# A change to a kernel

A Trainium2 kernel in Tile. Each change is traced through the code before it is run; then its result is given, and at the end why.

## The inputs

From the reference program:

~~~python
D_MODEL = 2048
BATCH = 1
SEQ = 256
DEPTH = 1
A_HEADS = 8
A_HEAD_DIM = 128
A_WIDTH = A_HEADS * A_HEAD_DIM
MOBA_BLOCK = 256
MOBA_TOPK = 3
MOBA_QBLOCK = 64
R_HEADS = 4
R_QK_DIM = 256
R_V_DIM = 512
R_QK_WIDTH = R_HEADS * R_QK_DIM
R_V_WIDTH = R_HEADS * R_V_DIM
R_CHUNK = 256
_FF_RAW = -(-8 * D_MODEL // 3)
D_FF = -(-_FF_RAW // 256) * 256
EPS = 1e-6
SEQ_ALIGN = 256
GLA_HEADS = 4
GLA_DK = 128
GLA_DV = 256
GLA_RANK = 16
GLA_TAU = 16.0
GLA_CHUNK = 64
DIFF_HEADS = 4
DIFF_DQK = 128
DIFF_DV = 2 * DIFF_DQK
Q_BLOCK = 128
D_FF_2 = 5632
CONV_W = 3
GLA_QK = GLA_HEADS * GLA_DK
GLA_V = GLA_HEADS * GLA_DV
DIFF_QK = DIFF_HEADS * 2 * DIFF_DQK
DIFF_V = DIFF_HEADS * DIFF_DV
MIX_WIDTH = GLA_V + DIFF_V
IN_SPLITS = (GLA_QK, GLA_QK, GLA_V, GLA_V, GLA_RANK, DIFF_QK, DIFF_QK, DIFF_V)
IN_COLS = sum(IN_SPLITS)
_drawn_inputs = setup_inputs
def setup_inputs(seed=0):
    out = dict(first_inputs(seed))
    for name, value in second_inputs(seed + 1).items():
        if name != "x":
            out[name + "_2"] = value
    return out
def setup_inputs(seed=0):
    import zlib
    import numpy as np
    out = dict(_drawn_inputs(seed))
    spreads = {}
    factors = {'q_norm': 8.0, 'k_norm': 8.0, 'b_alpha_2': 3.052, 'lambda_q1_2': 8.0, 'conv_b_2': 5.383}
    for name, (base, spread) in spreads.items():
        noise = np.random.default_rng([zlib.crc32(name.encode()), seed]).standard_normal(out[name].shape)
        drawn = base * np.exp(spread * noise) if base else spread * noise
        out[name] = __import__('jax').numpy.asarray(drawn.astype(out[name].dtype))
    for name, factor in factors.items():
        out[name] = (out[name] * factor).astype(out[name].dtype)
    return out
~~~

## The kernel

This version passes the check below.

~~~python
import math
from collections import deque
from contextlib import ExitStack
import numpy as np
import concourse.bass as bass
import concourse.tile as tile
from concourse import bacc, mybir
from concourse.bass_utils import run_bass_kernel_spmd
F32 = mybir.dt.float32
F32R = mybir.dt.float32r
AF = mybir.ActivationFunctionType
ALU = mybir.AluOpType
AX = mybir.AxisListType
P = 128
S = 256
D = 2048
KT = D // P
EPS = 1e-6
FF = 5632
NHF = FF // P // 2
A_HEADS = 8
R_HEADS = 4
G_HEADS = 4
D_HEADS = 4
LEVELS = (1, 2, 4, 8, 16, 32, 64)
NEG = -1.0e30
SC128 = 128 ** -0.5
SLOTS = 15
LEAD_DMA = 5
LEAD_SPLIT = 2
RAW_BUFS = 4
PART_BUFS = 4
ACC_BUFS = 4
class Sched:
    def __init__(self, nc, wpool, blocks):
        self.nc, self.wp, self.blocks = nc, wpool, blocks
        self.n_dma = self.n_split = self.pos = 0
        self.raw, self.parts = {}, {}
        self.now = 0
        self.timed = deque()
        self.work = (deque(), deque())
        self.pre, self.post = [], []
        self.ended = deque()
    def later(self, n, fn):
        self.timed.append((self.now + n, fn))
    @staticmethod
    def cuts(block, n):
        return [slice(0, n)] if block else [slice(0, n // 2), slice(n // 2, n)]
    def load(self, upto):
        while self.n_dma <= min(upto, len(self.blocks) - 1):
            src = self.blocks[self.n_dma]
            n = src.shape[1]
            raw = self.wp.tile([P, 1024], F32, name="wraw", tag="wraw", bufs=RAW_BUFS)
            for c in self.cuts(self.n_dma, n):
                self.nc.sync.dma_start(raw[:, c], src[:, c])
                if self.n_dma == 0:
                    self.between()
            self.raw[self.n_dma] = raw
            self.n_dma += 1
    def split(self, upto):
        nc = self.nc
        while self.n_split <= min(upto, len(self.blocks) - 1):
            n = self.blocks[self.n_split].shape[1]
            raw = self.raw.pop(self.n_split)
            hi = self.wp.tile([P, 1024], F32R, name="whi", tag="whi", bufs=PART_BUFS)
            lo = self.wp.tile([P, 1024], F32R, name="wlo", tag="wlo", bufs=PART_BUFS)
            for c in self.cuts(self.n_split, n):
                nc.scalar.activation(hi[:, c], raw[:, c], AF.Copy)
                nc.vector.tensor_tensor(lo[:, c], raw[:, c], hi[:, c].bitcast(F32), op=ALU.subtract)
                if self.n_split == 0:
                    self.between()
            self.parts[self.n_split] = (hi, lo)
            self.n_split += 1
    def advance(self, g):
        where = next(g, None)
        if where == "pre":
            self.pre.append(g)
        elif where == "post":
            self.post.append(g)
    def take(self, n=1):
        pre, self.pre = self.pre, []
        for g in pre:
            self.advance(g)
        last = self.pos + n - 1
        self.load(last + LEAD_DMA)
        self.split(self.pos + LEAD_SPLIT)
        post, self.post = self.post, []
        for g in post:
            self.advance(g)
        got = [self.parts.pop(self.pos + i) for i in range(n)]
        self.pos += n
        return got
    def end(self, cond, fn, *args):
        self.ended.append((cond, fn, args))
    def drain(self, most=0):
        while self.ended:
            cond, fn, args = self.ended[0]
            if not cond():
                if len(self.ended) <= most:
                    return
                if not self.step():
                    assert self.timed
                    self.run_timed()
                continue
            self.ended.popleft()
            g = fn(*args)
            if g is not None:
                self.advance(g)
    def run_timed(self):
        self.now += 1
        due = [f for n, f in self.timed if n <= self.now]
        self.timed = deque((n, f) for n, f in self.timed if n > self.now)
        for f in due:
            f()
    def tick(self):
        self.run_timed()
        self.step()
    def step(self):
        some = False
        for w in self.work:
            while w:
                try:
                    next(w[0])
                    some = True
                    break
                except StopIteration:
                    w.popleft()
        return some
    def flush(self):
        self.drain()
        while self.timed or self.pre or self.post:
            for g in [*self.pre, *self.post]:
                (self.pre if g in self.pre else self.post).remove(g)
                self.advance(g)
            self.run_timed()
def body(ctx, tc, A, outT):
    nc = tc.nc
    cst = ctx.enter_context(tc.tile_pool(name="cst", bufs=1))
    big = ctx.enter_context(tc.tile_pool(name="big", bufs=SLOTS))
    wpool = ctx.enter_context(tc.tile_pool(name="wpool", bufs=1))
    tmp = ctx.enter_context(tc.tile_pool(name="tmp", bufs=1))
    ps = ctx.enter_context(tc.tile_pool(name="ps", bufs=1, space=bass.MemoryType.PSUM))
    ctx.enter_context(tc.manual_schedule())
    def slot(shape, dt=F32, name="slot"):
        return big.tile(shape, dt, name=name, tag="T8", bufs=SLOTS)
    def t256(name):
        return tmp.tile([P, S], F32, name=name, tag="u", bufs=9)
    def t384(name):
        return tmp.tile([P, 384], F32, name=name, tag="v", bufs=5)
    def t512(name):
        return tmp.tile([P, 512], F32, name=name, tag="w", bufs=3)
    def small(n, name, bufs=2):
        return tmp.tile([P, n], F32, name=name, tag=name, bufs=bufs)
    def mtile():
        return ps.tile([P, 512], F32, name="m", tag="m", bufs=3)
    def const(name, queue=nc.gpsimd):
        src = A[name]
        t = cst.tile(list(src.shape), F32, name="c_" + name, tag="c_" + name)
        queue.dma_start(t, src)
        return t
    def copy(out, in_, scale=None):
        if scale is None:
            nc.scalar.activation(out, in_, AF.Copy)
        else:
            nc.scalar.activation(out, in_, AF.Identity, scale=scale)
    def tt(out, a, b, op):
        nc.vector.tensor_tensor(out, a, b, op=op)
    def stt(out, a, s, b, op0, op1):
        nc.vector.scalar_tensor_tensor(out, a, s, b, op0=op0, op1=op1)
    def halves(dst, src, scale=None):
        copy(dst[:, 0], src, scale)
        hi = dst[:, 0].bitcast(F32)
        if scale is None:
            tt(dst[:, 1], src, hi, ALU.subtract)
        else:
            stt(dst[:, 1], src, scale, hi, ALU.mult, ALU.subtract)
    def total(out, acc):
        t = tmp.tile([P, S], F32, name="t", tag="t", bufs=3)
        copy(t, acc[:, S:])
        tt(out, acc[:, :S], t, ALU.add)
    xin = [slot([P, 8, S], name="xin") for _ in range(2)]
    g_mix = const("norm_mix", nc.scalar)
    ident = const("ident")
    relm = const("relm")
    gains = {n: const(n) for n in ("norm_ffn", "attn_pre_norm_2", "attn_post_norm_2",
                                   "ffn_pre_norm_2", "ffn_post_norm_2", "gla_norm_2", "diff_norm_2",
                                   "qk_norm", "lams", "conv_w_2", "conv_b_2")}
    ones = cst.tile([P, P], F32, name="ones")
    nc.vector.memset(ones, 1.0)
    warm = cst.tile([P, 1], F32, name="warm")
    nc.scalar.activation(warm, ones[:, 0:1], AF.Square)
    neghalf = cst.tile([P, 32], F32, name="neghalf")
    nc.vector.memset(neghalf, -0.5)
    arow = [cst.tile([P, S + 2], F32, name=f"arow{i}", tag=f"arow{i}") for i in range(2)]
    for a in arow:
        nc.vector.memset(a[:, :2], 0.0)
    tasks = []
    def yes():
        return True
    def T(arr, f, nk, rhs, evac, when=yes, order=None):
        ks = order or [list(range(k, min(k + 8, nk))) for k in range(0, nk, 8)]
        tasks.append(("T", [arr[f, :, c[0] * P:(c[-1] + 1) * P] for c in ks], ks, rhs, [evac], when))
    def pair(arr, fs, nk, rhs, evacs, when=yes):
        ks = [list(range(k, min(k + 8, nk))) for k in range(0, nk, 8)]
        tasks.append(("T", [arr[f, :, c[0] * P:(c[-1] + 1) * P] for c in ks for f in fs], ks, rhs, evacs, when))
    def V(arr, g, lhs, evac):
        tasks.append(("V", [arr[g, c].rearrange("p a b -> p (a b)") for c in range(KT // 2)], None, lhs, evac, yes))
    def C(fn):
        tasks.append(("C", [], None, None, fn, yes))
    st = {}
    class Norm:
        def __init__(self, name, n, dim):
            self.name, self.n, self.dim, self.i = name, n, dim, 0
            self.ready = False
        def feed(self, src):
            if self.i == 0:
                self.acc = tmp.tile([P, S], F32, name="nacc", tag="nacc", bufs=1)
                nc.scalar.activation(self.acc, src, AF.Square)
            else:
                sq = tmp.tile([P, S], F32, name="sq", tag="sq", bufs=3)
                nc.scalar.activation(sq, src, AF.Square)
            self.i += 1
            last = self.i == self.n
            if self.i > 1:
                yield "pre"
                tt(self.acc, self.acc, sq, ALU.add)
            if last:
                q.later(1, lambda: self.close(self.acc))
        def close(self, total, wait=2):
            m = mtile()
            for k in range(2):
                nc.tensor.matmul(m[:, k:k + 1], total[:, k * P:(k + 1) * P], ones[:, 0:1], start=True, stop=True)
            ms = small(2, "ms")
            nc.vector.tensor_scalar(ms, m[:, :2], 1.0 / self.dim, EPS, op0=ALU.mult, op1=ALU.add)
            self.r = cst.tile([P, 2], F32, name="r_" + self.name)
            nc.gpsimd.tensor_tensor(self.r, ms, neghalf[:, :2], op=ALU.pow)
            q.later(wait, self.spread)
        def spread(self):
            m = bcast(self.r)
            self.bc_ps = m[:, :S]
            self.bc = tmp.tile([P, S], F32, name="rbc", tag="rbc", bufs=2)
            copy(self.bc, m[:, :S])
            self.ready = True
    nx, n1, n2, nm, n3, nf = [Norm(n, KT, D) for n in ("x", "x1", "x2", "m", "x3", "f")]
    def row_rstd(sqs, dim, out2):
        m = mtile()
        for i, sq in enumerate(sqs):
            for k in range(2):
                nc.tensor.matmul(m[:, k:k + 1], sq[:, k * P:(k + 1) * P], ones[:, 0:1],
                                 start=(i == 0 and k == 0), stop=(i == len(sqs) - 1), skip_group_check=True)
        ms = small(2, "ms")
        nc.vector.tensor_scalar(ms, m[:, :2], 1.0 / dim, EPS, op0=ALU.mult, op1=ALU.add)
        nc.gpsimd.tensor_tensor(out2, ms, neghalf[:, :2], op=ALU.pow)
    def bcast(col2):
        m = mtile()
        for k in range(2):
            nc.tensor.transpose(m[:, k * P:(k + 1) * P], col2[:, k:k + 1].to_broadcast([P, P]), ident)
        return m
    def new_hx(key):
        st[key] = [None] * 4
    def hx_part(key, f):
        if st[key][f // 4] is None:
            st[key][f // 4] = slot([P, 4, 2, S], F32R, name=key)
        return st[key][f // 4][:, f % 4]
    def rhs_of(key):
        return lambda k: st[key][k // 4][:, k % 4]
    hx1 = rhs_of("hx1")
    def alloc(key, shape, n=None, dt=F32):
        def fn():
            st[key] = slot(shape, dt, name=key) if n is None else [slot(shape, dt, name=key) for _ in range(n)]
        C(fn)
    st["qks"] = None
    def qk_evac(key, f, base):
        def evac(acc):
            y = st[key][:, f]
            total(y, acc)
            yield "post"
            sq = tmp.tile([P, S], F32, name="sq", tag="sq", bufs=3)
            nc.scalar.activation(sq, y, AF.Square)
            def stats():
                if st["qks"] is None:
                    st["qks"] = mtile()
                for k in range(2):
                    c = base + 2 * f + k
                    nc.tensor.matmul(st["qks"][:, c:c + 1], sq[:, k * P:(k + 1) * P], ones[:, 0:1],
                                     start=True, stop=True)
            q.later(1, stats)
        return evac
    def raw_evac(key, f):
        return lambda acc: total(st[key][:, f], acc)
    alloc("qa", [P, 8, S])
    alloc("ka", [P, 8, S])
    for f in range(8):
        T(A["w_qa"], f, KT, hx1, qk_evac("qa", f, 0))
    for f in range(8):
        T(A["w_ka"], f, KT, hx1, qk_evac("ka", f, 16))
    def attention():
        yield
        yield
        r = nx.r
        r2 = small(2, "r2")
        tt(r2, r, r, ALU.mult)
        f32t = small(32, "qkf", 1)
        ms = small(32, "qkm", 1)
        tt(ms.rearrange("p (a b) -> p a b", b=2), st["qks"][:, :32].rearrange("p (a b) -> p a b", b=2),
           r2[:, None, :].to_broadcast([P, 16, 2]), ALU.mult)
        nc.vector.tensor_scalar(ms, ms, 1.0 / 128, EPS, op0=ALU.mult, op1=ALU.add)
        nc.gpsimd.tensor_tensor(f32t, ms, neghalf, op=ALU.pow)
        gqk = small(1, "gqk", 1)
        stt(gqk, gains["qk_norm"][:, 0:1], SC128, gains["qk_norm"][:, 1:2], ALU.mult, ALU.mult)
        yield
        yield
        tt(f32t.rearrange("p (a b) -> p a b", b=2), f32t.rearrange("p (a b) -> p a b", b=2),
           r[:, None, :].to_broadcast([P, 16, 2]), ALU.mult)
        yield
        st["oa"] = [slot([P, 4, 2, S], F32R, name="oa") for _ in range(2)]
        for h in range(A_HEADS):
            m = bcast(f32t[:, 16 + 2 * h:18 + 2 * h])
            kh = t256("kh")
            stt(kh, st["ka"][:, h], gqk, m[:, :S], ALU.mult, ALU.mult)
            yield
            pexp = yield from softmax_rows(st["qa"][:, h], kh, f32t[:, 2 * h:2 * h + 2], -(2.0 ** -(h + 1)))
            p, rs = pexp
            nc.vector.tensor_scalar(p[:, :P], p[:, :P], rs[:, 0:1], None, op0=ALU.mult)
            nc.vector.tensor_scalar(p[:, P:], p[:, P:], rs[:, 1:2], None, op0=ALU.mult)
            yield
            pt = transpose_rows(p)
            while ("va", h // 4) not in st:
                yield
            yield
            m = mtile()
            va = st["va"]
            nc.tensor.matmul(m[:, :S], va[:, 0, h * P:(h + 1) * P], pt[:, :S], start=True, stop=False)
            nc.tensor.matmul(m[:, P:S], va[:, 1, h * P:(h + 1) * P], pt[:, S:], start=False, stop=True)
            halves(st["oa"][h // 4][:, h % 4], m[:, :S])
            yield
    def softmax_rows(qT, kT, fq, slope, scale2=None):
        m = mtile()
        nc.tensor.matmul(m[:, :P], qT[:, :P], kT[:, :P], start=True, stop=True)
        nc.tensor.matmul(m[:, P:384], qT[:, P:], kT, start=True, stop=True)
        s = t384("s")
        copy(s[:, :P], m[:, :P], fq[:, 0:1])
        copy(s[:, P:], m[:, P:384], fq[:, 1:2])
        stt(s, relm, slope, s, ALU.mult, ALU.add)
        nmx = small(2, "nmx")
        nc.vector.tensor_reduce(nmx[:, 0:1], s[:, :P], axis=AX.X, op=ALU.max, negate=True)
        nc.vector.tensor_reduce(nmx[:, 1:2], s[:, P:], axis=AX.X, op=ALU.max, negate=True)
        yield
        sums = small(2, "sums", 4)
        nc.scalar.activation(s[:, :P], s[:, :P], AF.Exp, bias=nmx[:, 0:1], accum_out=sums[:, 0:1])
        nc.scalar.activation(s[:, P:], s[:, P:], AF.Exp, bias=nmx[:, 1:2], accum_out=sums[:, 1:2])
        rs = small(2, "rs", 4)
        nc.vector.reciprocal(rs, sums)
        return s, rs
    def transpose_rows(p):
        m = mtile()
        nc.tensor.transpose(m[:, :P], p[:, :P], ident)
        nc.tensor.transpose(m[:, P:S], p[:, P:S], ident)
        nc.tensor.transpose(m[:, S:384], p[:, S:384], ident)
        pt = t384("pt")
        copy(pt, m[:, :384])
        return pt
    C(lambda: q.work[0].append(attention()))
    alloc("va", [P, 2, 1024])
    def v_evac(key, g, norm):
        def evac(accs):
            for k in range(2):
                copy(st[key][:, k, g * 512:(g + 1) * 512], accs[k], norm.r[:, k:k + 1])
            yield "pre"
            yield "pre"
            st[(key, g)] = True
        return evac
    for g in range(2):
        V(A["w_va"], g, hx1, v_evac("va", g, nx))
    alloc("qr", [P, 8, S])
    alloc("kr", [P, 8, S])
    for f in range(8):
        T(A["w_qr"], f, KT, hx1, raw_evac("qr", f))
    for f in range(8):
        T(A["w_kr"], f, KT, hx1, raw_evac("kr", f))
    def vr_evac(g):
        def evac(accs):
            if g % 2 == 0:
                st[f"vr{g // 2}"] = slot([P, 2, 2, 512], name="vr")
            dst = st[f"vr{g // 2}"][:, g % 2]
            for k in range(2):
                sm = small(1, "vsum", 4)
                nc.scalar.activation(dst[:, k], accs[k], AF.Identity, scale=nx.r[:, k:k + 1], accum_out=sm)
                mean = small(1, "vmean", 4)
                nc.vector.tensor_scalar(mean, sm, 1.0 / 512, None, op0=ALU.mult)
                nc.vector.tensor_scalar(dst[:, k], dst[:, k], mean, None, op0=ALU.subtract)
            yield "pre"
            yield "pre"
            st[("vr", g)] = True
        return evac
    def retention():
        dec = slot([P, R_HEADS, 384], name="decay")
        nc.gpsimd.dma_start(dec, A["decay"])
        st["z"] = [None, None]
        r = nx.r
        for h in range(R_HEADS):
            rdec = t384("rdec")
            nc.gpsimd.tensor_tensor(rdec[:, :S], dec[:, h, :S], nx.bc, op=ALU.mult)
            nc.gpsimd.tensor_tensor(rdec[:, S:], dec[:, h, S:], nx.bc[:, P:], op=ALU.mult)
            if h % 2 == 0:
                st["z"][h // 2] = slot([P, 8, S], name="z")
            z = st["z"][h // 2][:, (h % 2) * 4:(h % 2) * 4 + 4]
            yield
            m = mtile()
            qr, kr = st["qr"], st["kr"]
            for c in range(2):
                nc.tensor.matmul(m[:, :S], kr[:, 2 * h + c, :P], qr[:, 2 * h + c, :], start=(c == 0), stop=(c == 1))
            for c in range(2):
                nc.tensor.matmul(m[:, S:384], kr[:, 2 * h + c, P:], qr[:, 2 * h + c, P:],
                                 start=(c == 0), stop=(c == 1))
            it = t384("it")
            stt(it[:, :S], m[:, :S], r[:, 0:1], rdec[:, :S], ALU.mult, ALU.mult)
            stt(it[:, S:], m[:, S:384], r[:, 1:2], rdec[:, S:], ALU.mult, ALU.mult)
            yield
            while ("vr", h) not in st:
                yield
            v = st[f"vr{h // 2}"][:, h % 2]
            sqs = []
            for e2 in range(2):
                m = mtile()
                for e in range(2):
                    c = (2 * e2 + e) * P
                    nc.tensor.matmul(m[:, e * S:(e + 1) * S], v[:, 0, c:c + P], it[:, :S], start=True, stop=False)
                    nc.tensor.matmul(m[:, e * S + P:(e + 1) * S], v[:, 1, c:c + P], it[:, S:], start=False, stop=True)
                copy(z[:, 2 * e2:2 * e2 + 2].rearrange("p a b -> p (a b)"), m)
                sq = t512("sq2")
                nc.scalar.activation(sq, m, AF.Square)
                sqs += [sq[:, :S], sq[:, S:]]
                yield
            rstd = small(2, "rstd")
            row_rstd(sqs, 512, rstd)
            yield
            yield
            m = bcast(rstd)
            tt(z, z, m[:, None, :S].to_broadcast([P, 4, S]), ALU.mult)
            st[("z", h)] = True
            yield
    C(lambda: q.work[0].append(retention()))
    for g in range(4):
        V(A["w_vr"], g, hx1, vr_evac(g))
    def gated(dst_key, z_of, f, n, by_tanh=False):
        def evac(acc):
            g = t256("g")
            total(g, acc)
            tt(g, g, n.bc, ALU.mult)
            yield "post"
            if by_tanh:
                sg = t256("sg")
                nc.scalar.activation(sg, g, AF.Tanh, scale=0.5)
                yield "pre"
                stt(g, sg, 1.0, g, ALU.add, ALU.mult)
                stt(g, g, 0.5, z_of(f), ALU.mult, ALU.mult)
            else:
                nc.scalar.activation(g, g, AF.Silu)
                yield "pre"
                tt(g, g, z_of(f), ALU.mult)
            yield "post"
            if f % 4 == 0:
                st.setdefault(dst_key, []).append(slot([P, 4, 2, S], F32R, name=dst_key))
            halves(st[dst_key][f // 4][:, f % 4], g)
        return evac
    for f in range(16):
        T(A["w_gr"], f, KT, hx1, gated("orr", lambda f: st["z"][f // 8][:, f % 8], f, nx),
          when=lambda h=f // 4: ("z", h) in st)
    def gate_evac(key, func, n):
        def evac(acc):
            g = t256("g")
            total(g, acc)
            tt(g, g, n.bc, ALU.mult)
            yield "post"
            nc.scalar.activation(g, g, func)
            st[key] = g
        return evac
    def attn_out(f):
        def evac(acc):
            y = t256("ma")
            total(y, acc)
            tt(y, y, st.pop(("sa", f)), ALU.mult)
            st[("ma", f)] = y
        return evac
    def ret_out(f):
        def evac(acc):
            y = t256("g")
            total(y, acc)
            tt(y, y, st.pop(("sr", f)), ALU.mult)
            tt(y, y, st.pop(("ma", f)), ALU.add)
            yield "post"
            if f % 4 == 0:
                st.setdefault("mg", []).append(slot([P, 4, 2, S], F32R, name="mg"))
            halves(st["mg"][f // 4][:, f % 4], y)
        return evac
    for f in range(16):
        T(A["w_ga"], f, KT, hx1, gate_evac(("sa", f), AF.Sigmoid, nx))
        T(A["w_gret"], f, KT, hx1, gate_evac(("sr", f), AF.Sigmoid, nx))
        T(A["w_oa"], f, 8, rhs_of("oa"), attn_out(f))
        T(A["w_or"], f, KT, rhs_of("orr"), ret_out(f))
    def load_x(f):
        def fn():
            if f < KT:
                xr = t256("xr")
                nc.gpsimd.dma_start(xr, A["x"][:, f])
                st[("xr", f)] = xr
        return fn
    def wout_evac(f):
        def evac(acc):
            if f == 0:
                st["x1"] = [slot([P, 8, S], name="x1") for _ in range(2)]
                new_hx("hx2")
            y = st["x1"][f // 8][:, f % 8]
            total(y, acc)
            tt(y, y, st.pop(("xr", f)), ALU.add)
            yield "post"
            halves(hx_part("hx2", f), y, gains["norm_ffn"][:, f:f + 1])
            yield from n1.feed(y)
        return evac
    C(load_x(0))
    C(load_x(1))
    for f in range(16):
        C(load_x(f + 2))
        T(A["w_out"], f, KT, rhs_of("mg"), wout_evac(f))
    def act_part(f):
        if f % 4 == 0:
            st["act"].append(slot([P, 4, 2, S], F32R, name="act"))
        return st["act"][f // 4][:, f % 4]
    def ffn_u(n, f):
        def evac(acc):
            u = t256("g")
            total(u, acc)
            tt(u, u, n.bc, ALU.mult)
            while ("gate", f) not in st:
                yield "pre"
            tt(u, u, st.pop(("gate", f)), ALU.mult)
            yield "post"
            halves(act_part(f), u)
        return evac
    def reset_act():
        st["act"] = []
    def x1_add(half, f):
        def evac(acc):
            y = st["x1"][f // 8][:, f % 8]
            u = t256("g")
            total(u, acc)
            tt(y, y, u, ALU.add)
            if half == 1:
                yield "post"
                if f == 0:
                    new_hx("hx3")
                halves(hx_part("hx3", f), y, gains["attn_pre_norm_2"][:, f:f + 1])
                yield from n2.feed(y)
        return evac
    for half in range(2):
        C(reset_act)
        for f in range(NHF):
            T(A["w_f1"], half * NHF + f, KT, rhs_of("hx2"), gate_evac(("gate", f), AF.Silu, n1),
              when=lambda: n1.ready)
            T(A["w_f1"], 2 * NHF + half * NHF + f, KT, rhs_of("hx2"), ffn_u(n1, f), when=lambda: n1.ready)
        for f in range(16):
            T(A["w_f1o"][half], f, NHF, rhs_of("act"), x1_add(half, f))
    hx3 = rhs_of("hx3")
    def scaled_evac(key, f, n):
        def evac(acc):
            y = st[key][:, f]
            total(y, acc)
            tt(y, y, n.bc, ALU.mult)
        return evac
    def ga_evac(acc):
        g = t256("gaT")
        total(g, acc)
        tt(g, g, n2.bc, ALU.mult)
        nc.vector.memset(g[32:33, :], 1.0)
        st["gaT"] = g
        q.work[0].append(gla_scores())
    def gla_scores():
        lmr = slot([P, 12, P], name="lmr")
        nc.gpsimd.dma_start(lmr, A["lm"])
        mk = slot([P, 12, P], name="mk")
        nc.gpsimd.dma_start(mk[:, :8], A["mk"])
        up = mk[:, 8:].rearrange("p a b -> p (a b)")
        nc.gpsimd.dma_start(up, A["w_alpha_up_2"])
        yield
        lm = slot([P, 12, P], F32R, name="lm")
        copy(lm, lmr)
        la = slot([P, 2, 2, 512], F32R, name="la")
        z = [t512("z") for _ in range(2)]
        e = slot([P, 2, 512], name="e")
        for k in range(2):
            m = mtile()
            nc.tensor.matmul(m, st["gaT"][:, k * P:(k + 1) * P], up, start=True, stop=True)
            copy(z[k], m)
            nc.scalar.activation(e[:, k], m, AF.Abs)
            yield
        nc.scalar.activation(e, e, AF.Exp, scale=-1.0)
        yield
        yield
        nc.scalar.activation(e, e, AF.Ln, bias=ones[:, 0:1])
        yield
        yield
        for k in range(2):
            stt(z[k], z[k], 0.0, e[:, k], ALU.min, ALU.subtract)
            yield
            copy(la[:, 0, k], z[k])
            tt(la[:, 1, k], z[k], la[:, 0, k].bitcast(F32), ALU.subtract)
            yield
        st["sct"] = slot([P, G_HEADS, 384], name="sct")
        while "gqk_done" not in st:
            yield
        for h in range(G_HEADS):
            qT, kT = st["gqk"][:, h], st["gqk"][:, 4 + h]
            hs = slice(h * P, (h + 1) * P)
            E = slot([P, 8, S], name="E")
            for c in range(2):
                for k in range(2):
                    m = mtile()
                    mv = lm[:, (4 * (k + 1) if c else 0):(4 * (k + 1) if c else 0) + 4].rearrange("p a b -> p (a b)")
                    nc.tensor.matmul(m, la[:, 0, k, hs], mv, start=True, stop=False)
                    nc.tensor.matmul(m, la[:, 1, k, hs], mv, start=False, stop=True)
                    nc.scalar.activation(E[:, 4 * c:4 * c + 4, k * P:(k + 1) * P],
                                         m.rearrange("p (a b) -> p a b", b=P), AF.Exp)
                yield
            prev = None
            for lev in range(len(LEVELS) + 3):
                if lev == 0:
                    cur = (qT, kT)
                elif lev <= len(LEVELS):
                    ql, kl = t256("Ql"), t256("Kl")
                    nc.gpsimd.tensor_tensor(kl, E[:, lev - 1], kT, op=ALU.mult)
                    tt(ql, E[:, lev - 1], qT, ALU.mult)
                    cur = (ql, kl)
                elif lev == len(LEVELS) + 1:
                    ql = t256("Ql")
                    tt(ql[:, :P], E[:, 7, :P], kT[:, :P], ALU.mult)
                    tt(ql[:, P:], E[:, 7, P:], qT[:, P:], ALU.mult)
                    cur = (ql, None)
                if prev is not None:
                    m = mtile()
                    if prev[1] is None:
                        nc.tensor.matmul(m[:, :P], prev[0][:, :P], prev[0][:, P:], start=True, stop=True)
                        nc.scalar.activation(st["sct"][:, h, P:S], m[:, :P], AF.Copy, scale=SC128)
                    else:
                        for k in range(2):
                            ks = slice(k * P, (k + 1) * P)
                            nc.tensor.matmul(m[:, ks], prev[1][:, ks], prev[0][:, ks], start=True, stop=True)
                        mv = m[:, :S].rearrange("p (a b) -> p a b", a=2)
                        mask = mk[:, lev - 1][:, None, :].to_broadcast([P, 2, P])
                        dst = st["sct"][:, h, :].rearrange("p (a b) -> p a b", b=P)[:, 0:3:2]
                        if lev == 1:
                            tt(dst, mv, mask, ALU.mult)
                        else:
                            x = t256("Ex")
                            xv = x.rearrange("p (a b) -> p a b", a=2)
                            tt(xv, mv, mask, ALU.mult)
                            tt(dst, dst, xv, ALU.add)
                prev = cur
                yield
    T(A["w_ga2"], 0, KT, hx3, ga_evac, when=lambda: n2.ready)
    alloc("gqk", [P, 8, S])
    for f in range(8):
        T(A["w_gqk"], f, KT, hx3, scaled_evac("gqk", f, n2))
    def gqk_done():
        st["gqk_done"] = True
    C(gqk_done)
    alloc("dq", [P, 8, S])
    for f in range(8):
        T(A["w_dq"], f, KT, hx3, raw_evac("dq", f))
    alloc("dk", [P, 8, S])
    for f in range(8):
        T(A["w_dk"], f, KT, hx3, scaled_evac("dk", f, n2))
    def diff():
        pr = small(2, "lamp", 1)
        tt(pr, gains["lams"][:, 0:2], gains["lams"][:, 2:4], ALU.mult)
        yield
        m = mtile()
        nc.tensor.matmul(m[:, :2], ones, pr, start=True, stop=True)
        le = small(2, "lame", 1)
        nc.scalar.activation(le, m[:, :2], AF.Exp)
        nlam = small(1, "nlam", 1)
        lam0 = 0.8 - 0.6 * math.exp(0.0)
        stt(nlam, le[:, 1:2], -lam0, le[:, 0:1], ALU.add, ALU.subtract)
        rsc = small(2, "rsc", 1)
        nc.vector.tensor_scalar(rsc, n2.r, SC128, None, op0=ALU.mult)
        dg = small(2, "dg", 1)
        nc.vector.tensor_scalar(dg, gains["diff_norm_2"], 1.0 - lam0, None, op0=ALU.mult)
        st["ob"] = []
        yield
        for h in range(D_HEADS):
            slope = -(2.0 ** (-8.0 * (h + 1) / D_HEADS))
            pp = []
            for c in range(2):
                pp.append((yield from softmax_rows(st["dq"][:, 2 * h + c], st["dk"][:, 2 * h + c], rsc, slope)))
                yield
            (p1, rs1), (p2, rs2) = pp
            nc.vector.tensor_scalar(rs2, rs2, nlam, None, op0=ALU.mult)
            for sl, k in ((slice(0, P), 0), (slice(P, 384), 1)):
                nc.vector.tensor_scalar(p1[:, sl], p1[:, sl], rs1[:, k:k + 1], None, op0=ALU.mult)
                stt(p1[:, sl], p2[:, sl], rs2[:, k:k + 1], p1[:, sl], ALU.mult, ALU.add)
            yield
            pt = transpose_rows(p1)
            yield
            while ("dv", h // 2) not in st:
                yield
            dv = st["dv"]
            m = mtile()
            for e in range(2):
                c = h * 256 + e * P
                nc.tensor.matmul(m[:, e * S:(e + 1) * S], dv[:, 0, c:c + P], pt[:, :S], start=True, stop=False)
                nc.tensor.matmul(m[:, e * S + P:(e + 1) * S], dv[:, 1, c:c + P], pt[:, S:], start=False, stop=True)
            o = t512("o2").rearrange("p (a b) -> p a b", a=2)
            copy(o.rearrange("p a b -> p (a b)"), m)
            sq = t512("sq2")
            nc.scalar.activation(sq, m, AF.Square)
            yield
            rstd = small(2, "rstd")
            row_rstd([sq[:, :S], sq[:, S:]], 256, rstd)
            yield
            yield
            m = bcast(rstd)
            if h % 2 == 0:
                st["ob"].append(slot([P, 4, 2, S], F32R, name="ob"))
            for e in range(2):
                stt(o[:, e], o[:, e], dg[:, e:e + 1], m[:, :S], ALU.mult, ALU.mult)
                f = 2 * h + e
                halves(st["ob"][f // 4][:, f % 4], o[:, e])
            yield
        st["ob_done"] = True
    def gla_out():
        st["og"] = slot([P, 8, S], name="og")
        for h in range(G_HEADS):
            while ("gv", h // 2) not in st:
                yield
            gv, sct = st["gv"], st["sct"]
            m = mtile()
            for e in range(2):
                c = h * 256 + e * P
                nc.tensor.matmul(m[:, e * S:(e + 1) * S], gv[:, 0, c:c + P], sct[:, h, :S], start=True, stop=False)
                nc.tensor.matmul(m[:, e * S + P:(e + 1) * S], gv[:, 1, c:c + P], sct[:, h, S:], start=False, stop=True)
            o = st["og"][:, 2 * h:2 * h + 2]
            copy(o.rearrange("p a b -> p (a b)"), m)
            sq = t512("sq2")
            nc.scalar.activation(sq, m, AF.Square)
            yield
            rstd = small(2, "rstd")
            row_rstd([sq[:, :S], sq[:, S:]], 256, rstd)
            yield
            yield
            m = bcast(rstd)
            for e in range(2):
                stt(o[:, e], o[:, e], gains["gla_norm_2"][:, e:e + 1], m[:, :S], ALU.mult, ALU.mult)
            st[("og", h)] = True
            yield
    C(lambda: q.work[1].append(diff()))
    alloc("dv", [P, 2, 1024])
    for g in range(2):
        V(A["w_dv"], g, hx3, v_evac("dv", g, n2))
    alloc("gv", [P, 2, 1024])
    C(lambda: q.work[0].append(gla_out()))
    for g in range(2):
        V(A["w_gv"], g, hx3, v_evac("gv", g, n2))
    for f in range(8):
        T(A["w_gg"], f, KT, hx3, gated("og_hl", lambda f: st["og"][:, f], f, n2, by_tanh=True),
          when=lambda h=f // 2: ("og", h) in st)
    def all_mixed():
        q.drain()
        while "ob_done" not in st:
            assert q.step()
    C(all_mixed)
    def mix_rhs(k):
        return st["og_hl"][k // 4][:, k % 4] if k < 8 else st["ob"][k // 4 - 2][:, k % 4]
    def wo2_evac(f):
        def evac(acc):
            if f == 0:
                st["mm"] = [slot([P, 8, S], name="mm") for _ in range(2)]
            y = st["mm"][f // 8][:, f % 8]
            total(y, acc)
            yield "post"
            yield from nm.feed(y)
            yield "post"
            copy(y, y, gains["attn_post_norm_2"][:, f:f + 1])
        return evac
    for f in range(16):
        T(A["w_o_2"], f, KT, mix_rhs, wo2_evac(f), order=[list(range(8, 16)), list(range(8))])
    def post_mix():
        q.flush()
        q.load(q.pos + LEAD_DMA)
        new_hx("hx4")
        st["sq4"] = []
        st["make"] = make_hx4()
        st["made"] = 0
    def make_hx4():
        for i in range(18):
            if i < 16:
                y = st["mm"][i // 8][:, i % 8]
                x = st["x1"][i // 8][:, i % 8]
                tt(y, y, nm.bc_ps, ALU.mult)
                nc.gpsimd.tensor_tensor(x, x, y, op=ALU.add)
            if i in (4, 6):
                q.split(q.pos + i // 2 - 2)
            if i in (9, 13, 17):
                square4((i - 9) // 4)
            if i >= 2:
                f = i - 2
                halves(hx_part("hx4", f), st["x1"][f // 8][:, f % 8], gains["ffn_pre_norm_2"][:, f:f + 1])
                st["made"] = f + 1
                if f == 15:
                    q.work[0].append(stats4())
                yield
    def hx4(k):
        while st["made"] < min(k + 3, 16):
            next(st["make"], None)
        return st["hx4"][k // 4][:, k % 4]
    def square4(i):
        st["sq4"].append(slot([P, 4, S], name="sq4"))
        nc.scalar.activation(st["sq4"][i], st["x1"][i // 2][:, (i % 2) * 4:(i % 2) * 4 + 4], AF.Square)
    def stats4():
        a, b = st["sq4"][:2]
        tt(a, a, b, ALU.add)
        square4(3)
        yield
        c, d = st["sq4"][2:]
        tt(c, c, d, ALU.add)
        tt(a, a, c, ALU.add)
        tt(a[:, :2], a[:, :2], a[:, 2:4], ALU.add)
        tt(a[:, 0], a[:, 0], a[:, 1], ALU.add)
        yield
        n3.close(a[:, 0], 1)
    C(post_mix)
    cw, cb = gains["conv_w_2"], gains["conv_b_2"]
    def conv_a(f, i):
        def evac(acc):
            a = arow[i % 2]
            y = a[:, 2:]
            total(y, acc)
            tt(y, y, n3.bc, ALU.mult)
            yield "post"
            c = t256("g")
            nc.scalar.activation(c, y, AF.Identity, scale=cw[:, 2, f:f + 1], bias=cb[:, f:f + 1])
            stt(c, a[:, 1:S + 1], cw[:, 1, f:f + 1], c, ALU.mult, ALU.add)
            stt(c, a[:, 0:S], cw[:, 0, f:f + 1], c, ALU.mult, ALU.add)
            yield "post"
            nc.scalar.activation(c, c, AF.Gelu_apprx_tanh)
            st[("gate", i)] = c
        return evac
    def f_out(half, f):
        def evac(acc):
            if half == 0:
                if f == 0:
                    st["ff"] = [slot([P, 8, S], name="ff") for _ in range(2)]
                total(st["ff"][f // 8][:, f % 8], acc)
            else:
                y = st["ff"][f // 8][:, f % 8]
                u = t256("g")
                total(u, acc)
                tt(y, y, u, ALU.add)
                yield "post"
                yield from nf.feed(y)
                copy(y, y, gains["ffn_post_norm_2"][:, f:f + 1])
        return evac
    for half in range(2):
        C(reset_act)
        fs = list(range(NHF))
        if half == 0:
            pair(A["w_f2"], (0, 2 * NHF), KT, hx4, [conv_a(0, 0), ffn_u(n3, 0)], when=lambda: n3.ready)
            fs = fs[1:]
        for f in fs:
            T(A["w_f2"], half * NHF + f, KT, rhs_of("hx4"), conv_a(half * NHF + f, f), when=lambda: n3.ready)
            T(A["w_f2"], 2 * NHF + half * NHF + f, KT, rhs_of("hx4"), ffn_u(n3, f), when=lambda: n3.ready)
        for f in range(16):
            T(A["w_f2o"][half], f, NHF, rhs_of("act"), f_out(half, f))
    def finish():
        q.flush()
        for f in range(16):
            y = st["ff"][f // 8][:, f % 8]
            x = st["x1"][f // 8][:, f % 8]
            tt(y, y, nf.bc_ps, ALU.mult)
            if f % 3:
                nc.gpsimd.tensor_tensor(y, y, x, op=ALU.add)
            else:
                tt(y, y, x, ALU.add)
            if f % 2 == 1:
                nc.sync.dma_start(outT[:, f - 1:f + 1], st["ff"][f // 8][:, f % 8 - 1:f % 8 + 1])
    C(finish)
    blocks = [b for t in tasks for b in t[1]]
    q = Sched(nc, wpool, blocks)
    new_hx("hx1")
    loads = iter((range(0, 2), range(2, 6), range(6, 8), range(8, 12), range(12, 16)))
    hxs = iter(range(16))
    def load_x1():
        r = next(loads)
        nc.sync.dma_start(xin[r[0] // 8][:, r[0] % 8:r[-1] % 8 + 1], A["x"][:, r[0]:r[-1] + 1])
    def split_x(n):
        for f in [next(hxs) for _ in range(n)]:
            halves(hx_part("hx1", f), xin[f // 8][:, f % 8], g_mix[:, f:f + 1])
    q.between = load_x1
    q.load(0)
    load_x1()
    load_x1()
    q.load(1)
    load_x1()
    q.load(LEAD_DMA - 1)
    q.between = lambda: split_x(3)
    split_x(2)
    q.split(0)
    q.split(1)
    split_x(8)
    def x_stats():
        yield
        for i in range(4):
            v = xin[i // 2][:, (i % 2) * 4:(i % 2) * 4 + 4]
            nc.scalar.activation(v, v, AF.Square)
            yield
        a, b = xin
        tt(a, a, b, ALU.add)
        yield
        tt(a[:, :4], a[:, :4], a[:, 4:], ALU.add)
        yield
        tt(a[:, :2], a[:, :2], a[:, 2:4], ALU.add)
        tt(a[:, 0], a[:, 0], a[:, 1], ALU.add)
        yield
        nx.close(a[:, 0])
    q.work[0].append(x_stats())
    def acc_tile():
        return ps.tile([P, 512], F32, name="acc", tag="acc", bufs=ACC_BUFS)
    for kind, blks, ks, src, evac, when in tasks:
        if kind == "C":
            evac()
        elif kind == "T":
            q.drain(ACC_BUFS - len(evac))
            accs = [acc_tile() for _ in evac]
            first, last = ks[0][0], ks[-1][-1]
            for chunk in ks:
                src(chunk[0])
                parts = q.take(len(evac))
                for i, k in enumerate(chunk):
                    x = src(k)
                    w = slice(i * P, (i + 1) * P)
                    for acc, (hi, lo) in zip(accs, parts):
                        nc.tensor.matmul(acc, hi[:, w], x.rearrange("p a b -> p (a b)"),
                                         start=(k == first), stop=False, skip_group_check=True)
                        nc.tensor.matmul(acc[:, S:], lo[:, w], x[:, 0],
                                         start=False, stop=(k == last), skip_group_check=True)
                if chunk is ks[-1]:
                    for e, acc in zip(evac, accs):
                        q.end(when, e, acc)
                q.drain(ACC_BUFS)
                q.tick()
        else:
            q.drain(ACC_BUFS - 2)
            accs = [acc_tile() for _ in range(2)]
            for n in range(len(blks)):
                (hi, lo), = q.take()
                for k in range(2):
                    for i in range(2):
                        x = src(2 * n + i)[:, :, k * P:(k + 1) * P]
                        w = slice(i * 512, (i + 1) * 512)
                        b, e = n == 0 and i == 0, n == len(blks) - 1 and i == 1
                        nc.tensor.matmul(accs[k], x[:, 0], hi[:, w], start=b, stop=False)
                        nc.tensor.matmul(accs[k], x[:, 1], hi[:, w], start=False, stop=False)
                        nc.tensor.matmul(accs[k], x[:, 0], lo[:, w], start=False, stop=e)
                if n == len(blks) - 1:
                    q.end(when, evac, accs)
                q.drain(ACC_BUFS)
                q.tick()
    assert not any(q.work) and not q.timed and not q.pre and not q.post
def _consts():
    i = np.arange(S)
    rel = i[:, None] - i[None, :]
    relm = np.where(rel >= 0, rel, -NEG).astype(np.float32)
    relm = np.concatenate([relm[:P, :P], relm[P:]], axis=1)
    decay = np.zeros((P, R_HEADS, 384), np.float32)
    for h in range(R_HEADS):
        lg = math.log(1.0 - 2.0 ** (-5.0 - h))
        d = np.where(rel >= 0, np.exp(lg * np.maximum(rel, 0)), 0.0) * 256 ** -0.5
        decay[:, h, :S] = d.T[:P]
        decay[:, h, S:] = d.T[P:, P:]
    t = np.arange(P)
    lm = np.zeros((P, 12, P), np.float32)
    mk = np.zeros((P, 8, P), np.float32)
    mk[:, 0] = np.eye(P) * SC128
    for n, L in enumerate(LEVELS):
        blk = t // L
        odd = blk % 2 == 1
        start, end = blk * L, blk * L + L - 1
        for c in range(P):
            if odd[c]:
                lm[start[c]:c + 1, n, c] = 1.0 / 16
            else:
                lm[c + 1:end[c] + 1, n, c] = 1.0 / 16
        mk[:, n + 1] = ((blk[None, :] == blk[:, None] + 1) & odd[None, :]) * SC128
    lm[:, 7] = (t[:, None] > t[None, :]) / 16.0
    lm[:, 8:11] = lm[:, 4:7]
    lm[:, 11] = (t[:, None] <= t[None, :]) / 16.0
    return {"ident": np.eye(P, dtype=np.float32), "relm": relm, "decay": decay, "lm": lm, "mk": mk}
def _tblk(w):
    k, f = w.shape
    return np.ascontiguousarray(w.reshape(k // P, P, f // P, P).transpose(2, 1, 0, 3).reshape(f // P, P, k))
def _vblk(w):
    k, f = w.shape
    return np.ascontiguousarray(w.reshape(k // (2 * P), 2, P, f // 512, 512).transpose(3, 0, 2, 1, 4))
def _cols(g):
    return np.ascontiguousarray(g.reshape(-1, P).T)
def _layout(a):
    r = _consts()
    r["x"] = np.ascontiguousarray(a["x"][0].T.reshape(KT, P, S).transpose(1, 0, 2))
    w = a["w_in"][0]
    o = np.cumsum([0, 1024, 1024, 1024, 1024, 1024, 2048, 2048, 2048, 2048])
    for i, (n, f) in enumerate((("w_qa", _tblk), ("w_ka", _tblk), ("w_va", _vblk), ("w_qr", _tblk), ("w_kr", _tblk),
                                ("w_vr", _vblk), ("w_gr", _tblk), ("w_ga", _tblk), ("w_gret", _tblk))):
        r[n] = f(w[:, o[i]:o[i + 1]])
    r["w_oa"] = _tblk(a["w_o_attn"][0])
    r["w_or"] = _tblk(a["w_o_ret"][0])
    r["w_out"] = _tblk(a["w_out"][0])
    r["w_f1"] = _tblk(a["w_ffn_in"][0])
    r["w_f1o"] = np.stack([_tblk(m) for m in np.split(a["w_ffn_out"][0], 2)])
    w = a["w_in_2"][0]
    o = np.cumsum([0, 512, 512, 1024, 1024, 16, 1024, 1024, 1024])
    r["w_gqk"] = _tblk(w[:, :o[2]])
    for i, n, f in ((2, "w_gv", _vblk), (3, "w_gg", _tblk), (5, "w_dq", _tblk), (6, "w_dk", _tblk), (7, "w_dv", _vblk)):
        r[n] = f(w[:, o[i]:o[i + 1]])
    ga = np.zeros((D, P), np.float32)
    ga[:, :16] = w[:, o[4]:o[5]]
    r["w_ga2"] = _tblk(ga)
    up = np.zeros((P, 512), np.float32)
    up[:16] = a["w_alpha_up_2"][0]
    up[32] = a["b_alpha_2"][0]
    r["w_alpha_up_2"] = up
    r["w_o_2"] = _tblk(a["w_o_2"][0])
    r["w_f2"] = _tblk(a["w_ffn_in_2"][0])
    r["w_f2o"] = np.stack([_tblk(m) for m in np.split(a["w_ffn_out_2"][0], 2)])
    for n in ("norm_mix", "norm_ffn", "attn_pre_norm_2", "attn_post_norm_2", "ffn_pre_norm_2", "ffn_post_norm_2",
              "gla_norm_2", "diff_norm_2", "conv_b_2"):
        r[n] = _cols(a[n][0])
    r["conv_w_2"] = np.ascontiguousarray(a["conv_w_2"][0].reshape(3, FF // P, P).transpose(2, 0, 1))
    r["qk_norm"] = np.stack([a["q_norm"][0], a["k_norm"][0]], axis=1)
    r["lams"] = np.stack([a[n][0] for n in ("lambda_q1_2", "lambda_q2_2", "lambda_k1_2", "lambda_k2_2")], axis=1)
    return r
def kernel(**inputs):
    arrays = _layout({n: np.asarray(v) for n, v in inputs.items()})
    nc = bacc.Bacc("TRN2", target_bir_lowering=False, num_devices=1)
    aps = {n: nc.dram_tensor("in_" + n, v.shape, F32, kind="ExternalInput").ap() for n, v in arrays.items()}
    out = nc.dram_tensor("out", (P, KT, S), F32, kind="ExternalOutput").ap()
    with tile.TileContext(nc) as tc, ExitStack() as ctx:
        body(ctx, tc, aps, out)
    r = run_bass_kernel_spmd(nc, [{"in_" + n: v for n, v in arrays.items()}], core_ids=[0])
    got = r.results[0]["out"]
    return np.ascontiguousarray(got.transpose(2, 1, 0).reshape(1, S, D))
~~~

## The check

Each version is built for the chip and then run in the instruction-level simulator with its race detector on. The run must end, and the outputs must be finite and agree with the reference within bounds. A version can fail by a data race, a semaphore race, a deadlock, NaN or inf, wrong values, a read of memory that it has not written, or a refusal by the build. The simulator fills memory that was never written with NaN and refuses most reads of bytes that still belong to an earlier tile. Tile gives a tile its slot at its first write; tiles of one tag take their slots in the order in which the code first writes them, while other ready work may be reordered; a deadlock over slots is found when the kernel is built.

## Change 1, to the kernel above

~~~diff
--- before.py
+++ after.py
@@ -153,10 +153,14 @@
         return tmp.tile([P, n], F32, name=name, tag=name, bufs=bufs)
     def mtile():
         return ps.tile([P, 512], F32, name="m", tag="m", bufs=3)
-    def const(name, queue=nc.gpsimd):
+    late = []
+    def const(name, queue=None):
         src = A[name]
         t = cst.tile(list(src.shape), F32, name="c_" + name, tag="c_" + name)
-        queue.dma_start(t, src)
+        if queue is None:
+            late.append((t, src))
+        else:
+            queue.dma_start(t, src)
         return t
     def copy(out, in_, scale=None):
         if scale is None:
@@ -242,12 +246,10 @@
             copy(self.bc, m[:, :S])
             self.ready = True
     nx, n1, n2, nm, n3, nf = [Norm(n, KT, D) for n in ("x", "x1", "x2", "m", "x3", "f")]
-    def row_rstd(sqs, dim, out2):
+    def row_rstd(sq, dim, out2):
         m = mtile()
-        for i, sq in enumerate(sqs):
-            for k in range(2):
-                nc.tensor.matmul(m[:, k:k + 1], sq[:, k * P:(k + 1) * P], ones[:, 0:1],
-                                 start=(i == 0 and k == 0), stop=(i == len(sqs) - 1), skip_group_check=True)
+        for k in range(2):
+            nc.tensor.matmul(m[:, k:k + 1], sq[:, k * P:(k + 1) * P], ones[:, 0:1], start=True, stop=True)
         ms = small(2, "ms")
         nc.vector.tensor_scalar(ms, m[:, :2], 1.0 / dim, EPS, op0=ALU.mult, op1=ALU.add)
         nc.gpsimd.tensor_tensor(out2, ms, neghalf[:, :2], op=ALU.pow)
@@ -430,10 +432,13 @@
                 copy(z[:, 2 * e2:2 * e2 + 2].rearrange("p a b -> p (a b)"), m)
                 sq = t512("sq2")
                 nc.scalar.activation(sq, m, AF.Square)
-                sqs += [sq[:, :S], sq[:, S:]]
+                sqs.append(sq)
                 yield
+            tt(sqs[0], sqs[0], sqs[1], ALU.add)
+            tt(sqs[0][:, :S], sqs[0][:, :S], sqs[0][:, S:], ALU.add)
+            yield
             rstd = small(2, "rstd")
-            row_rstd(sqs, 512, rstd)
+            row_rstd(sqs[0][:, :S], 512, rstd)
             yield
             yield
             m = bcast(rstd)
@@ -714,8 +719,10 @@
             sq = t512("sq2")
             nc.scalar.activation(sq, m, AF.Square)
             yield
+            tt(sq[:, :S], sq[:, :S], sq[:, S:], ALU.add)
+            yield
             rstd = small(2, "rstd")
-            row_rstd([sq[:, :S], sq[:, S:]], 256, rstd)
+            row_rstd(sq[:, :S], 256, rstd)
             yield
             yield
             m = bcast(rstd)
@@ -743,8 +750,10 @@
             sq = t512("sq2")
             nc.scalar.activation(sq, m, AF.Square)
             yield
+            tt(sq[:, :S], sq[:, :S], sq[:, S:], ALU.add)
+            yield
             rstd = small(2, "rstd")
-            row_rstd([sq[:, :S], sq[:, S:]], 256, rstd)
+            row_rstd(sq[:, :S], 256, rstd)
             yield
             yield
             m = bcast(rstd)
@@ -886,26 +895,27 @@
     blocks = [b for t in tasks for b in t[1]]
     q = Sched(nc, wpool, blocks)
     new_hx("hx1")
-    loads = iter((range(0, 2), range(2, 6), range(6, 8), range(8, 12), range(12, 16)))
+    loads = iter(range(0, 16, 2))
     hxs = iter(range(16))
-    def load_x1():
-        r = next(loads)
-        nc.sync.dma_start(xin[r[0] // 8][:, r[0] % 8:r[-1] % 8 + 1], A["x"][:, r[0]:r[-1] + 1])
+    def load_x1(n=1):
+        for f in [next(loads) for _ in range(n)]:
+            nc.sync.dma_start(xin[f // 8][:, f % 8:f % 8 + 2], A["x"][:, f:f + 2])
     def split_x(n):
         for f in [next(hxs) for _ in range(n)]:
             halves(hx_part("hx1", f), xin[f // 8][:, f % 8], g_mix[:, f:f + 1])
-    q.between = load_x1
+    q.between = lambda: load_x1(2)
     q.load(0)
     load_x1()
-    load_x1()
     q.load(1)
-    load_x1()
+    load_x1(3)
     q.load(LEAD_DMA - 1)
-    q.between = lambda: split_x(3)
+    for t, src in late:
+        nc.sync.dma_start(t, src)
+    q.between = lambda: split_x(4)
+    q.split(0)
     split_x(2)
-    q.split(0)
     q.split(1)
-    split_x(8)
+    split_x(6)
     def x_stats():
         yield
         for i in range(4):
~~~

### Trace

1. The hunks in order.
 - `const` now queues `(t, src)` in `late` unless a queue is given. Only `norm_mix` keeps `nc.scalar`.
 - `row_rstd` takes one [P, 256] operand and issues two matmuls, each `start=True, stop=True`, into columns 0 and 1 of an `m` bank.
 - `retention` keeps two `sq2` tiles (tag "w", 3 buffers), adds them on VectorE, folds the halves, and gains one yield per head.
 - `gla_out` and `diff` each add one fold and one yield per head.
 - The prologue moves `x` in pairs, issues `late` on the sync queue after `q.load(LEAD_DMA - 1)`, and regroups `split_x`.

2. Do the late constants have a writer before their first reader? Before the loop `for t, src in late`, the emitted instructions are memsets, the `warm` activation (reads `ones`), the `norm_mix` DMA and the `x` and weight loads. `ident`, `relm` and `gains` are read only in code that runs in the main loop. `split_x` reads `g_mix` alone. Every write therefore precedes its reads in the code, and Tile derives the waits.

3. Could the late DMAs sit behind something that waits for them? `q.load(4)` completes the loads of blocks 0 to 4 into `RAW_BUFS = 4`, so block 4 waits on the sync queue until raw tile 0 is free, and the late DMAs queue behind it. Raw 0 is freed by `split(0)`: its ACT copy and VectorE subtract, with `split_x(4)` between the halves. Those need raw 0, `xin` and `g_mix`. All `xin` loads stand before `q.load(4)`, and `g_mix` is on the scalar queue. No late constant is on that path, so there is no cycle.

4. Iterator counts. `cuts(0, n)` gives two pieces, so `between` runs twice.
 - Loads: 2+2 gives f = 0, 2, 4, 6; `load_x1()` gives 8; `load_x1(3)` gives 10, 12, 14. That is eight of eight, each `[:, f % 8:f % 8 + 2]`, with the last ending at 8.
 - Splits: 4+4, then 2, then 6, which is sixteen. `split(1)` does not call `between`, since `n_split` is 1.
 - The first matmul and `x_stats` come later. `x_stats` squares `xin` in place only after all the halves have been emitted.

5. Does `start=True` on k = 1 spoil column 0? The Trainium skill's PSUM page says `first_mm` clears bits over the bank, not data. Column 0 is a finished one-matmul sum and nothing adds to it again, so both columns hold their values.

 The old form summed [P, 256] pieces: four for 512 features, two for 256. The new one adds those same pieces first: `sqs[0]+sqs[1]`, then columns `:S` plus `S:`. Column index is e*256 + token, so the fold is over features, and the 1/512 and 1/256 still fit. In-place operands coincide exactly or are disjoint. Both inputs start at partition 0, so the VectorE page's mixed-quadrant hang does not arise, and the later readers are other instructions that Tile orders.

6. Tag "w", 3 buffers, with longer lives. `retention` holds two and runs after `attention` in the same queue. `diff` holds `o2` and `sq2`; `gla_out` holds one `sq2`. The sum is three. `gla_scores` has its two `z`, but they are finished before `gqk_done`, long before `diff` starts. Tag "rstd" has two buffers and at most two users, `diff` and `gla_out`.

7. Do the extra yields push tag T8 past `SLOTS = 15`? `orr` first.
 - At `orr[2]`, gated on ("z", 2): hx1 4, oa 2, qr, kr, vr1, dec, z 2, orr 3. That is 15. vr0 is dead, since heads 0 and 1 are emitted.
 - At `orr[1]` it is 14, at `orr[0]` 13.
 - `orr[3]` needs ("z", 3), after which qr, kr, vr1 and dec have had their last reads.

 The gates bound this however slow `retention` is.

8. The mixer phase has no such gate between `diff` and `og_hl`. Count ticks from the first dv block: dv 1–16, gv 17–32, w_gg 33–48.

 `gla_scores` has 48 head yields after `gqk_done`; dq and dk give 32 and dv 16, so it ends at tick 16. Its head 3 builds E at ticks 5 and 6, so `lm` and `la` are dead before dv is first written at 8.

 `diff` takes two yields, then 11 per head, with one wait for ("dv", 0), set by the take of iteration 10. Heads end at 14, 25, 36 and 47. `ob[0]` is written at 14, `ob[1]` at 36.

 `gla_out` finds ("gv", 0) at 26 and takes five steps a head: og 0 to 3 at 30, 35, 40 and 45. The w_gg ends are at 34+2f: f = 2 at 38, 4 at 42, 6 at 46, all after their gate, so no drain stalls.

9. T8 on that timeline. `og_hl[0]` is written two takes after f = 0 ends, at 36, just before `ob[1]`. Live then: x1 2, hx3 4, sct, gv, og, dq, dk, dv, ob 2, og_hl 1 = 15. It fits with none to spare.

 `og_hl[1]` comes at 44 and would be the sixteenth. Head 3 of `diff` starts at 37, and its second `softmax_rows`, at 39, makes the last read of dq and dk. dv is last read at 43, sct and gv at 41. So at 44 the count is well below 15.

10. Termination. `all_mixed` steps until `ob_done`, set at tick 48. `gla_out` finishes after 45. The vr and gv flags are set by two takes, which precede the first gated w_gg or w_gr end, so a `drain` that only steps cannot spin for ever. PSUM tag "m": every `m` in the changed generators is consumed before the next yield, so the new yields hold no bank longer.

11. Weighing. Values, flags and counts close. The riskiest new access is the T8 slot for `ob[1]` and `og_hl[1]` under the slower `diff`; the second `softmax_rows` call in head 3, which releases dq and dk at tick 39 before the write at 44, closes it. The second risk, late constants behind block 4, closes on `split(0)` needing only `xin`, raw 0 and `g_mix`. The forecast is that the version runs to its end with values in bounds.

Verdict before the run: it passes the check (chance of passing: 90 in 100).

### Result

The version passed the check.

## Why change 1 passed

A near version read memory that it had not written, or went out of bounds:

~~~text
RuntimeError: Attempt to read data for sbuf tensor xin_73 (id: 7) accessed memory that's uninitialized
~~~

From that version to this one:

~~~diff
--- before.py
+++ after.py
@@ -908,5 +908,5 @@
     load_x1()
     q.load(1)
-    load_x1(1)
+    load_x1(3)
     q.load(LEAD_DMA - 1)
     for t, src in late:
~~~

The easiest place to break was the regrouped `x` load. `loads = iter(range(0, 16, 2))` holds eight pairs, and nothing drains the remainder: each pair needs its own count. `q.load(0)` cuts block 0 in two, so `q.between = lambda: load_x1(2)` runs twice and issues 0, 2, 4, 6. `load_x1()` issues 8, and `load_x1(3)` issues 10, 12, 14. That is eight of eight, so both `xin` tiles are fully written before `split_x` reads them: 4 + 4 + 2 + 6 = 16 features.

The near version differs only in `load_x1(1)`, which stops after pair 10. Features 12 to 15, `xin[1][:, 4:8]`, then have no writer before `split_x` reads them, and no name or wait reveals it. `split_x(6)` covers features 10 to 15; its `halves` reads those bytes. The message names `xin_73` as read uninitialized. It does not say which `xin` tile or instruction; likely the second tile, at feature 12.

The rule, that the bytes `halves` reads here must have been written, comes from the message and the check; the counts come from the code. The kernel before the change was protected by five ranges covering 0 to 15, met by two `between` calls and three direct `load_x1()` calls.

The trace in hindsight. The forecast was right. Step 4 decided it: 2 + 2 + 1 + 3 pairs loaded, 4 + 4 + 2 + 6 features split, recounted and correct. It closes exactly the place where the near version fails, although step 11 ranked the T8 slots as the riskier point.

One count is off by one, with no effect on the verdict: step 7 finds 15 at `orr[2]` by counting `z` as 2, but the last read of `z[0]`, for f = 7, is emitted before `orr[2]` is first written at f = 8, so the gates leave at most 14 live there.

The recount of step 9 holds too: 15 live T8 tiles at tick 36, and 11 at tick 44 once dq, dk, dv, sct and gv are dead. The result settles the doubts of steps 3 and 7 to 10: the build found no slot deadlock and the run ended without a race. It settles nothing about a chip. No step rested on left-out lines.

To carry over. When a change regroups prologue loads drawn from an iterator by hand-counted calls, add up the calls, callbacks included, and compare the total with the iterator's length and with what the later reads cover.
